# A change to a kernel

A Trainium2 kernel in raw Bass. Each change is traced through the code before it is run; then its result is given, and at the end why.

## The inputs

From the reference program:

~~~python
D_MODEL = 1024
BATCH = 1
SEQ = 2048
DEPTH = 1
DEC_BATCH = 8
DEC_SEQ = 8
PAST_LEN = 8192
PAGE_SIZE = 128
HEAD_DIM = 64
H_A = 8
Q_LORA = 384
KV_LORA = 256
QK_NOPE = 64
QK_ROPE = 32
V_HEAD = 64
H_B = 4
DILATED_PATTERNS = ((128, 1), (512, 4), (2048, 16))
WIN_MAX = 2048
ROT_DIM = HEAD_DIM // 4
H_C = 4
N_MEM = 256
MIX_A = H_A * V_HEAD
MIX_B = H_B * HEAD_DIM
MIX_C = H_C * HEAD_DIM
MIX_WIDTH = MIX_A + MIX_B + MIX_C
ROPE_THETA = 500000.0
EPS = 1e-6
Q_BLOCK = 128
ATT_SCALE = HEAD_DIM ** -0.5
MLA_SCALE = (QK_NOPE + QK_ROPE) ** -0.5
PROJ_SIZES = (Q_LORA, KV_LORA, QK_ROPE, MIX_B, MIX_B, MIX_B, MIX_C, MIX_WIDTH)
D_PROJ = sum(PROJ_SIZES)
SPLIT_POINTS = tuple(int(c) for c in np.cumsum(PROJ_SIZES)[:-1])
kernel_name = 'hymba_mla_dilated_memxattn_decode_step'
_drawn_inputs = setup_inputs
def setup_inputs(seed: int = 0) -> dict:
    key = jax.random.key(seed)
    ks = jax.random.split(key, 21)
    n_pages = PAST_LEN // PAGE_SIZE
    n_used = DEC_BATCH * n_pages
    n_pool = n_used + n_used // 4
    buf_len = min(WIN_MAX, PAST_LEN)
    def normal(k, shape, scale=1.0):
        return jax.random.normal(k, shape, jnp.float32) * scale
    def gain(k, n):
        return 1.0 + normal(k, (DEPTH, n), 0.01)
    page_table = jax.random.permutation(ks[5], n_pool)[:n_used].reshape(DEC_BATCH, n_pages).astype(jnp.int32)
    return {
        'x_prompt': normal(ks[0], (BATCH, SEQ, D_MODEL)),
        'x_sample': normal(ks[1], (DEC_BATCH, DEC_SEQ, D_MODEL)),
        'mem_prompt': normal(ks[2], (BATCH, N_MEM, D_MODEL)),
        'cache_ckv': normal(ks[3], (DEPTH, n_pool, PAGE_SIZE, KV_LORA)),
        'cache_krope': normal(ks[4], (DEPTH, n_pool, PAGE_SIZE, QK_ROPE)),
        'page_table': page_table,
        'cache_win_k': normal(ks[6], (DEPTH, DEC_BATCH, buf_len, H_B, HEAD_DIM)),
        'cache_win_v': normal(ks[7], (DEPTH, DEC_BATCH, buf_len, H_B, HEAD_DIM)),
        'cache_mem_k': normal(ks[8], (DEPTH, DEC_BATCH, N_MEM, H_C, HEAD_DIM)),
        'cache_mem_v': normal(ks[9], (DEPTH, DEC_BATCH, N_MEM, H_C, HEAD_DIM)),
        'norm_in': gain(ks[10], D_MODEL),
        'w_in': normal(ks[11], (DEPTH, D_MODEL, D_PROJ), D_MODEL ** -0.5),
        'q_a_norm': gain(ks[12], Q_LORA),
        'w_uq': normal(ks[13], (DEPTH, Q_LORA, H_A, QK_NOPE + QK_ROPE), Q_LORA ** -0.5),
        'kv_a_norm': gain(ks[14], KV_LORA),
        'w_uk': normal(ks[15], (DEPTH, KV_LORA, H_A, QK_NOPE), KV_LORA ** -0.5),
        'w_uv': normal(ks[16], (DEPTH, KV_LORA, H_A, V_HEAD), KV_LORA ** -0.5),
        'mem_norm': gain(ks[17], D_MODEL),
        'w_mem_kv': normal(ks[18], (DEPTH, D_MODEL, 2 * MIX_C), D_MODEL ** -0.5),
        'w_out': normal(ks[19], (DEPTH, MIX_WIDTH, D_MODEL), MIX_WIDTH ** -0.5),
        'norm_final': 1.0 + normal(ks[20], (D_MODEL,), 0.01),
    }
def setup_inputs(seed=0):
    import zlib
    import numpy as np
    out = dict(_drawn_inputs(seed))
    spreads = {}
    factors = {'cache_ckv': 7.248,
     'cache_krope': 8.0,
     'norm_in': 5.728,
     'q_a_norm': 8.0,
     'kv_a_norm': 5.792,
     'mem_norm': 5.769,
     'norm_final': 5.872}
    for name, (base, spread) in spreads.items():
        noise = np.random.default_rng([zlib.crc32(name.encode()), seed]).standard_normal(out[name].shape)
        drawn = base * np.exp(spread * noise) if base else spread * noise
        out[name] = jnp.asarray(drawn.astype(out[name].dtype))
    for name, factor in factors.items():
        out[name] = (out[name] * factor).astype(out[name].dtype)
    return out
~~~

## The kernel

This version passes the check below. Parts that the changes do not touch are left out, as marked.

~~~python
from contextlib import ExitStack
import numpy as np
import concourse.bass as bass
from concourse import mybir
F32 = mybir.dt.float32
F32R = mybir.dt.float32r
I32 = mybir.dt.int32
ALU = mybir.AluOpType
ACT = mybir.ActivationFunctionType
AXX = mybir.AxisListType.X
P = 128
D = 1024
DK = D // P
SEQ = 2048
NT_PROMPT = SEQ // P
DEC_B, DEC_T = 8, 8
# ... lines 17 to 19 left out
H_A, NOPE, ROPE, VH = 8, 64, 32, 64
QL, KVL = 384, 256
H_B, H_C, HD = 4, 4, 64
# ... lines 23 to 32 left out
CHUNKS = [(0, QL + ROPE), (QL + ROPE, KVL + 256), (QL + ROPE + KVL + 256, 512), (QL + ROPE + KVL + 256 + 512, 256)]
# ... lines 34 to 36 left out
class Buffers:
# ... lines 38 to 40 left out
    def sb(self, name, shape, dt=F32):
        return self.stack.enter_context(self.nc.sbuf_tensor(f"{self.prefix}_{name}", shape, dt, side=self.side))
    def ps(self, name, shape):
        return self.stack.enter_context(self.nc.psum_tensor(f"{self.prefix}_{name}", shape, F32))
    def sem(self, name):
        self.sems.append(self.nc.alloc_semaphore(f"{self.prefix}_{name}"))
# ... lines 47 to 52 left out
    (lh, ll), (rh, rl) = lhs, rhs
    pe.matmul(out, lh, rh, start=start, stop=False)
    pe.matmul(out, lh, rl, start=False, stop=False)
    return pe.matmul(out, ll, rh, start=False, stop=stop)
def input_projection(nc, io, in_rms, mkT, mv):
    RAW = 3
    with ExitStack() as stack:
# ... lines 60 to 70 left out
        rows = b.sb("rows", [P, 2, D])
# ... lines 72 to 78 left out
        kr = b.sb("kr", [P, 2, ROPE])
# ... lines 80 to 112 left out
        def _(sp):
# ... lines 114 to 140 left out
            def store(n, u):
                sp.wait_ge(rope_done, n + 3)
                sp.wait_ge(act_evac, NC * n + 2 * NC)
                t = bass.ds(n * P, P)
                sp.dma_start(io["ckv_out"][t, :], ckv[:, u, :]).then_inc(stored, 16)
                sp.dma_start(io["kr_out"][t, :], kr[:, u, :]).then_inc(stored, 16)
                sp.dma_start(io["wk_out"][t, :].rearrange("t (h d) -> t h d", d=HD), qkb[:, u, H_B:, :]).then_inc(stored, 16)
                sp.dma_start(io["wv_out"][t, :], vb[:, u, :]).then_inc(stored, 16)
                sp.wait_ge(stored, n * 64 + 64)
                sp.sem_inc(staging_free, 1)
# ... lines 151 to 169 left out
        def _(pool):
            def store(n, u):
                t = bass.ds(n * P, P)
                dst = io["featT"].rearrange("(f p) t -> p f t", p=P)
                for g in range(3):
                    pool.wait_ge(tr_evac, n * 3 + g + 3)
                    if g == 1:
                        pool.dma_start(dst[:, 4:7, t], featT[:, g, 0:3, :]).then_inc(featT_stored, 16)
                        pool.dma_start(io["featT"][FB_KR * P:FB_KR * P + ROPE, t], featT[0:ROPE, g, 3, :]).then_inc(featT_stored, 16)
                    else:
                        pool.dma_start(dst[:, 4 * g:4 * g + 4, t], featT[:, g, :, :]).then_inc(featT_stored, 16)
                pool.wait_ge(featT_stored, n * 64 + 64)
                pool.sem_inc(featT_free, 3)
# ... lines 183 to 321 left out
        def _(pe):
            pe.sem_inc(proj_done, 2 * NC)
            def project(n, u, c):
# ... lines 325 to 329 left out
                c0, width = CHUNKS[c]
# ... lines 331 to 356 left out
            def first(c, k):
                c0, width = CHUNKS[c]
# ... lines 359 to 385 left out
class Host:
    CH, CW = 512, 256
# ... lines 388 to 395 left out
        self.qn_raw, self.qr_raw = (self.buf[:, SEQ + 2 * k * self.CW:SEQ + 2 * (k + 1) * self.CW].rearrange("p (u t) -> p u t", u=2) for k in range(2))
        self.first_loaded = b.sem("first_loaded")
class LatentWeights:
    CH = 512
# ... lines 400 to 415 left out
def prompt_windows_and_memory(nc, io, mkT, mv, ahead):
    REC = 256 + 2 * H_B
    NBUF, PART = 4, SEQ // 4
    with ExitStack() as stack:
# ... lines 420 to 430 left out
        bias = b.sb("bias", [P, 2, H_B])
# ... lines 432 to 436 left out
        part = b.sb("part", [P, NBUF, 3, H_B])
# ... lines 438 to 445 left out
        back = b.ps("back", [P, 512])
        consts, loaded, x_first, x_rest = b.sem("consts"), b.sem("loaded"), b.sem("x_first"), b.sem("x_rest")
        staged, scores_done, masked, biased, exp_done = (
# ... lines 449 to 501 left out
        def _(sp):
# ... lines 503 to 510 left out
            def load_ahead(w):
# ... lines 512 to 514 left out
                elif 5 <= w < 5 + SEQ // PART:
                    for dst, f in ((qT, FB_QB), (kT, FB_KB)):
                        part = slice((w - 5) * PART, (w - 4) * PART)
# ... lines 518 to 521 left out
            def slot(w, i, q, s, seg, stages, first):
                if 0 in stages and seg != "mem":
# ... lines 524 to 526 left out
                    for j in range(n):
                        at = 2 - n + j
# ... lines 529 to 563 left out
        def _(pool):
# ... lines 565 to 577 left out
            def split_ahead(step):
# ... lines 579 to 596 left out
                elif step < 6 + 2 * ahead.QK:
                    k, low = divmod(step - 6, 2)
# ... lines 599 to 711 left out
        def _(dve):
# ... lines 713 to 716 left out
            def slot(w, i, q, s, seg, stages, first):
                base = s * NT_PROMPT
                if 0 in stages:
# ... lines 720 to 735 left out
                    dve.tensor_scalar(bias[:, u, :], rec[:, q, 0, 256:256 + H_B], -ATT_SCALE, None, ALU.mult).then_inc(biased, 1)
                    if seg == "d1":
# ... lines 738 to 740 left out
                        dve.tensor_tensor(drop[:, q, :, :], maxima,
                                          top[:].rearrange("p (o h) -> p o h", o=1).broadcast_to([P, 3, H_B]), ALU.subtract).then_inc(dropped, 1)
# ... lines 743 to 756 left out
                if 2 in stages:
# ... lines 758 to 762 left out
                    if seg in ("d16", "d4"):
                        dve.tensor_copy(rec[:, qv, 0, 0:256], back[:, 0:256]).then_inc(result_done, 1)
# ... lines 765 to 777 left out
        rows = H_A * DEC_T
# ... lines 779 to 784 left out
class PromptState:
    CH = 512
    def __init__(self, b):
        self.val = b.sb("val", [P, NT_PROMPT, H_A, VH])
        self.kr_parts = b.sb("kr_parts", [P, SEQ], F32R)
# ... lines 790 to 793 left out
def prompt_latent_projections(nc, io, prompt, sample, ahead, host):
    CH = 512
# ... lines 796 to 804 left out
    Q = H_A * DEC_T
    by_head = lambda ap: ap.rearrange("p s (h t) -> p h s t", t=DEC_T)
    QK, KK = QL // P, KVL // P
    with ExitStack() as stack:
# ... lines 809 to 816 left out
        kr_parts = prompt.kr_parts
# ... lines 818 to 867 left out
        def _(sp):
# ... lines 869 to 880 left out
            for c in range(NCK):
                cols = slice(c * CH, (c + 1) * CH)
# ... lines 883 to 899 left out
                if c == NCK - 1:
# ... lines 901 to 905 left out
                    sp.dma_start(host.qn_raw[:, 0, :], io["mla_qn"][0:P, 0:host.CW]).then_inc(host.first_loaded, 16)
                    sp.dma_start(host.qr_raw[:, 0, :], io["mla_qr"][0:P, 0:host.CW]).then_inc(host.first_loaded, 16)
                sp.dma_start(io["mla_k"].rearrange("(g p) t -> p g t", p=P)[:, :, cols], k_nope[:]).then_inc(k_stored, 16)
# ... lines 909 to 913 left out
                sp.dma_start(io["mla_qn"].rearrange("(g p) t -> p g t", p=P)[:, :, cols], q_nope[:]).then_inc(qn_stored, 16)
        @block.gpsimd
        def _(pool):
# ... lines 917 to 934 left out
            for k in range(2):
                half = slice(k * SEQ // 2, (k + 1) * SEQ // 2)
                pool.tensor_copy(kr_parts[:, half], kr_raw[k]).then_inc(kr_high, 1)
                pool.wait_ge(kr_high, k + 1)
                for n, g in enumerate((1, 3)):
                    rest = slice(ROPE * g, ROPE * g + ROPE)
                    pool.tensor_tensor(kr_parts[rest, half], kr_raw[k][rest, :], kr_parts[rest, half].bitcast(F32), ALU.subtract).then_inc(kr_low, 1)
                    pool.wait_ge(kr_low, 2 * k + n + 1)
        @block.tensor
        def _(pe):
            def side_step(what, k):
# ... lines 946 to 960 left out
                elif what == "score":
                    pe.wait_ge(latent_kept, 2)
                    pe.wait_ge(q_rotated, 4)
                    for s in range(DEC_B):
                        mine = slice(s * DEC_T, (s + 1) * DEC_T)
# ... lines 966 to 1061 left out
        def _(dve):
            def split_ckv(c):
                dve.wait_ge(ckv_high, c + 1)
                dve.tensor_tensor(ckv_lo[:], ckv_raw[:], ckv_hi[:].bitcast(F32), ALU.subtract).then_inc(ckv_low, 1)
            def split_cq(c):
                dve.wait_ge(cq_high, c + 1)
                dve.tensor_tensor(cq_lo[:], cq_raw[:], cq_hi[:].bitcast(F32), ALU.subtract).then_inc(cq_low, 1)
# ... lines 1069 to 1071 left out
            def side_step(what, k):
# ... lines 1073 to 1083 left out
                elif what == "score":
# ... lines 1085 to 1090 left out
                    dve.tensor_tensor(p_new[:], p_new[:], by_new(top_new[:]), ALU.subtract).then_inc(new_link, 1)
                elif what == "turn":
                    dve.wait_ge(new_exp, 1)
                    dve.tensor_reduce(total[0:Q, :], p_new[:], AXX, ALU.add).then_inc(new_summed, 1)
# ... lines 1095 to 1098 left out
            for c in range(NCK):
# ... lines 1100 to 1104 left out
                cols = slice(c * CH, (c + 1) * CH)
                for i in range(PER):
# ... lines 1107 to 1118 left out
                    elif i < OUTS_V + OUTS_K:
# ... lines 1120 to 1122 left out
                    else:
# ... lines 1124 to 1129 left out
                        dve.tensor_tensor(turned_cos[:], src, cos[:, cols], ALU.mult).then_inc(dve_kept, 1)
                        dve.wait_ge(halves_swapped, n + 1)
                        dve.tensor_tensor(turned_sin[:], swapped[:], sin[:, cols], ALU.mult).then_inc(rope_parts, 1)
# ... lines 1133 to 1139 left out
def prompt_latent_attention(nc, io, prompt, sample, host):
    QB = 2
    CW = QB * P
    CH = 512
    NI = SEQ // CW
    UNITS = [(m, i) for m in range(H_A // 2) for i in (range(NI) if m % 2 == 0 else reversed(range(NI)))]
    NU = len(UNITS)
    def key_blocks(i, j):
        return QB * i + j + 1
    def width(u, j, c):
        return min(CH, key_blocks(UNITS[u][1], j) * P - c * CH)
    def chunks(i, j):
        return -(-key_blocks(i, j) * P // CH)
    STEPS_OF_SCORES = [(u, j, c) for u, (m, i) in enumerate(UNITS) for j in range(QB) for c in range(chunks(i, j))]
    SCORES = [(u, j, c, s) for u, j, c in STEPS_OF_SCORES for s in range(2)]
    PAIRS = [i + 1 for m, i in UNITS]
    first_of = {}
    for k, (u, j, c) in enumerate(STEPS_OF_SCORES):
        first_of.setdefault(u, k)
    unit_end = [first_of.get(u + 1, len(STEPS_OF_SCORES)) for u in range(NU)]
    score_at = {entry: n for n, entry in enumerate(SCORES)}
    rows_of_chunks = [(u, j) for u, (m, i) in enumerate(UNITS) for j in range(QB) if chunks(i, j) > 1]
    row_of_chunks = {row: n for n, row in enumerate(rows_of_chunks)}
    def groups(u):
        return -(-PAIRS[u] // 2)
    GROUPS = [(u, list(range(2 * g, min(2 * g + 2, PAIRS[u])))) for u in range(NU) for g in range(groups(u))]
    slots_of = [sum(2 * groups(v) for v in range(u)) for u in range(NU + 1)]
    SCORED_AHEAD = 2
    def scored_by(t):
        for u in range(NU):
            end = slots_of[u] - SCORED_AHEAD
            if t < end:
# ... lines 1172 to 1177 stand in the diff
            nonlocal k
# ... lines 1179 to 1206 stand in the diff
    pair_at = {(u, p): sum(PAIRS[:u]) + p for u in range(NU) for p in range(PAIRS[u])}
    def turns_until(r):
        return sum(what == "turn" for what, u, p in ring[:r])
    def last_turn(u):
        return ring_at["turn", u, PAIRS[u] - 1]
# ... lines 1212 to 1218 stand in the diff
        turned_into = [half[:].rearrange("p (a b) t -> p a b t", a=2)[:, a, :, :] for half in (prompt.q_nope, prompt.k_nope) for a in range(2)]
        RING = len(turned_into)
        outT = b.sb("outT", [P, 2, CW])
        out = b.sb("out", [P, 2, QB, 2, VH])
# ... lines 1223 to 1230 stand in the diff
        scores = b.ps("scores", [P, 3, CH])
        turned = b.ps("turned", [P, 2, 2, CH])
        outs = b.ps("outs", [P, CH])
        consts, k_loaded, q_loaded0, q_loaded1 = (b.sem(n) for n in ("consts", "k_loaded", "q_loaded0", "q_loaded1"))
        q_loaded = (q_loaded0, q_loaded1)
        q_high, q_ready, k_high, k_ready, padded = (b.sem(n) for n in ("q_high", "q_ready", "k_high", "k_ready", "padded"))
        first_q_high, first_q_ready, first_k_high, first_k_ready = (
            b.sem(n) for n in ("first_q_high", "first_q_ready", "first_k_high", "first_k_ready"))
        scores_done, masked, biased, exp_done = (b.sem(n) for n in ("scores_done", "masked", "biased", "exp_done"))
# ... lines 1240 to 1247 left out
        def _(sp):
            def load_q(u):
                m, i = UNITS[u]
                cols = slice(i * CW, (i + 1) * CW)
                if u == 2:
                    sp.wait_ge(first_q_ready, 2)
                elif u > 2:
                    sp.wait_ge(q_ready, 2 * (u - 2))
                if u == 6:
                    sp.wait_ge(prompt.qn_stored, 16 * SEQ // CH)
                    sp.wait_ge(prompt.qr_last_stored, 64)
                sp.dma_start(qn_raw[:, u % 2, :], io["mla_qn"][m * P:(m + 1) * P, cols]).then_inc(q_loaded[u % 2], 16)
                sp.dma_start(qr_raw[:, u % 2, :], io["mla_qr"][m * P:(m + 1) * P, cols]).then_inc(q_loaded[u % 2], 16)
            def load_first_k(c):
                cols = slice(c * CH, (c + 1) * CH)
                if c == SEQ // CH - 1:
                    sp.wait_ge(prompt.k_stored, 16 * SEQ // CH)
                sp.dma_start(k_raw[:, cols], io["mla_k"][0:P, cols]).then_inc(first_k_loaded[c], 16)
            def load_k(m):
                if m == 1:
                    sp.wait_ge(first_k_ready, 4)
                else:
                    sp.wait_ge(k_ready, 4 * (m - 1))
                sp.dma_start(k_raw[:], io["mla_k"][m * P:(m + 1) * P, :]).then_inc(k_loaded, 16)
            def store(u):
                m, i = UNITS[u]
# ... lines 1274 to 1308 stand in the diff
                    pool.wait_ge(scores_done, 2 * unit_end[NI * (m - 1) - 1])
                cols = slice(c * CH, (c + 1) * CH)
                pool.tensor_copy(k_hi[:, m % 2, cols], k_raw[:, cols]).then_inc(k_high, 1)
                pool.wait_ge(k_high, 4 * (m - 1) + c + 1)
                pool.tensor_tensor(k_lo[:, m % 2, cols], k_raw[:, cols], k_hi[:, m % 2, cols].bitcast(F32), ALU.subtract).then_inc(k_ready, 1)
            pool.wait_ge(padded, 1)
            for u in range(1, NU):
                split_q(u)
                if u % NI in (5, 6) and u // NI + 1 < H_A // 2:
                    for c in (0, 1) if u % NI == 5 else (2, 3):
                        split_k(u // NI + 1, c)
# ... lines 1320 to 1322 left out
            pool.wait_ge(k_ready, 4 * (H_A // 2 - 1))
            pool.indirect_dma_start(host.page, None, ckv_rows, rows).then_inc(host.page_loaded, 16)
            pool.wait_ge(q_ready, 2 * (NU - 1))
            pool.indirect_dma_start(host.page_kr, None, kr_rows, rows).then_inc(host.page_kr_loaded, 16)
        @block.tensor
        def _(pe):
            def score(k):
                u, j, c = STEPS_OF_SCORES[k]
                m, i = UNITS[u]
                if j == 0 and c == 0:
                    if u == 0:
                        pe.wait_ge(first_q_ready, 2)
                    else:
                        pe.wait_ge(q_ready, 2 * u)
                if m == 0:
                    pe.wait_ge(first_k_ready, c + 1)
                elif u % NI == 0:
# ... lines 1340 to 1348 stand in the diff
                        if a == 0 and at >= 3:
                            pe.wait_ge(masked, at - 2)
                        rows = slice(64 * s, 64 * s + 64)
                        mm = pe.matmul(scores[:, at % 3, 0:n], lhs[rows, :], rhs[rows, :], start=a == 0, stop=a == len(parts) - 1)
                        if a == len(parts) - 1:
                            mm.then_inc(scores_done, 1)
            def slot_free(r):
                if r >= 2:
                    pe.wait_ge(turned_act, turns_until(r - 1))
                    pe.wait_ge(turned_dve, r - 1)
            def turn(u, p):
                i = UNITS[u][1]
                r = ring_at["turn", u, p]
                if r == 0:
                    pe.wait_ge(consts, 16)
                pe.wait_ge(exp_done, 2 * QB * (u + 1))
                slot_free(r)
                for kb in range(2):
                    at = 2 * p + kb
                    for w in range(2 * QB):
                        s, j = divmod(w, QB)
                        src = at
                        if at >= key_blocks(i, j):
# ... lines 1372 to 1374 left out
                        for lane in range(2):
                            rows = slice(64 * lane, 64 * lane + 64)
                            mm = pe.transpose(turned[:, r % 2, lane, (kb * 2 * QB + w) * 64:(kb * 2 * QB + w + 1) * 64],
                                              probs[rows, u % 2, w, src * P:(src + 1) * P], ident[rows, rows])
                mm.then_inc(ring_done, 1)
            def value(u, p):
                m, i = UNITS[u]
                g, r = pair_at[u, p], ring_at["turn", u, p]
# ... lines 1383 to 1386 left out
                for kb in range(2):
                    at = 2 * p + kb
                    q0 = max(0, at - QB * i) * P
                    for s in range(2):
                        mm = pe.matmul(outs[64 * s:64 * s + 64, q0:CW], val[:, at, 2 * m + s, :],
                                       turned_into[g % RING][:, kb, s * CW + q0:(s + 1) * CW], start=at == 0, stop=at == 2 * PAIRS[u] - 1)
                mm.then_inc(pv_done, 1)
            def back(u):
                r = ring_at["back", u, 0]
                pe.wait_ge(out_kept, u + 1)
                slot_free(r)
                for j in range(QB):
                    mm = pe.transpose(turned[:, r % 2, 0, j * P:(j + 1) * P], outT[:, u % 2, j * P:(j + 1) * P], ident)
                mm.then_inc(ring_done, 1)
            for what, a, p in STEPS:
                if what == "score":
                    score(a)
                elif what == "turn":
                    turn(a, p)
                elif what == "value":
                    value(a, p)
                else:
                    back(a)
        def kept_lanes(u, p, lane):
            g, r = pair_at[u, p], ring_at["turn", u, p]
            dst = turned_into[g % RING].rearrange("p b (j l) -> p (b j) l", l=P)[:, :, 64 * lane:64 * lane + 64]
            return dst, turned[:, r % 2, lane, :].rearrange("p (m l) -> p m l", l=64)
        @block.scalar
        def _(act):
            def cast_first_k(c):
                cols = slice(c * CH, (c + 1) * CH)
# ... lines 1418 to 1424 stand in the diff
                    act.wait_ge(masked, score_at[u, j, 0, s] + 1)
                row = probs[:, u % 2, w, 0:key_blocks(UNITS[u][1], j) * P]
                act.activation(row, row, ACT.Exp, bias=bias[:, at:at + 1], scale=-1.0, accum_out=total[:, at:at + 1]).then_inc(exp_done, 1)
            def keep_turned(u, p):
                g, r = pair_at[u, p], ring_at["turn", u, p]
                act.wait_ge(ring_done, r + 1)
                if g == 0:
                    act.wait_ge(prompt.qn_stored, 16 * SEQ // CH)
# ... lines 1433 to 1437 left out
                act.activation(dst, src, ACT.Copy).then_inc(turned_act, 1)
            def keep_out(u):
                act.wait_ge(pv_done, pair_at[u, PAIRS[u] - 1] + 1)
                if u >= 2:
                    act.wait_ge(ring_done, ring_at["back", u - 2, 0] + 1)
                act.activation(outT[:, u % 2, :], outs[:, 0:CW], ACT.Copy).then_inc(out_kept, 1)
            act.wait_ge(host.first_loaded, 48)
# ... lines 1445 to 1463 stand in the diff
        def _(dve):
            def split_first_k(c):
                cols = slice(c * CH, (c + 1) * CH)
                dve.wait_ge(first_k_high, c + 1)
                dve.tensor_tensor(k_lo[:, 0, cols], k_raw[:, cols], k_hi[:, 0, cols].bitcast(F32), ALU.subtract).then_inc(first_k_ready, 1)
# ... lines 1469 to 1486 stand in the diff
                if g == 0:
                    dve.wait_ge(prompt.qn_stored, 16 * SEQ // CH)
                if g == 2:
                    dve.wait_ge(prompt.k_stored, 16 * SEQ // CH)
                if g >= RING:
                    dve.wait_ge(pv_done, g - RING + 1)
# ... lines 1493 to 1499 stand in the diff
                dve.wait_ge(ring_done, r + 1)
                if u >= 2:
                    dve.wait_ge(stored[u % 2], 16 * (u // 2))
                dve.tensor_tensor(out[:, u % 2, :, :, :].rearrange("p j s d -> p (j s) d"),
                                  turned[:, r % 2, 0, 0:QB * P].rearrange("p (w d) -> p w d", d=VH),
                                  inv[:, rows].rearrange("p (w o) -> p w o", o=1).broadcast_to([P, 2 * QB, VH]), ALU.mult).then_inc(turned_dve, 1)
            dve.wait_ge(padded, 1)
            for n, (hi, lo, raw) in enumerate(((qn_hi, qn_lo, qn_raw), (qr_hi, qr_lo, qr_raw))):
# ... lines 1508 to 1510 left out
                dve.tensor_tensor(lo[:, 0, :], raw[:, 0, :], hi[:, 0, :].bitcast(F32), ALU.subtract).then_inc(first_q_ready, 1)
            dve.wait_ge(masks, 16)
            for what, a, p in STEPS:
                if what == "score":
                    u, j, c = STEPS_OF_SCORES[a]
# ... lines 1516 to 1519 left out
                elif what == "turn":
                    keep_turned(a, p)
                elif what == "back":
# ... lines 1523 to 1533 left out
        self.junk, self.y, self.rows = spare[:, D:], self.raw[0], self.pairs[1]
# ... lines 1535 to 1540 left out
def sample_attention(nc, io, sample, late, host):
    GK = 8 * PAGE
    NG = PAST // GK
    NP = DEC_B * NG
    Q = H_A * DEC_T
    W = H_B * DEC_T
    AHEAD = late.PAGES_AHEAD
# ... lines 1548 to 1569 left out
    M = GK // P
# ... lines 1571 to 1573 left out
    with ExitStack() as stack:
# ... lines 1575 to 1580 left out
        kr = b.sb("kr", [P, AHEAD, M * ROPE])
# ... lines 1582 to 1588 left out
        part = b.sb("part", [P, NP])
        swap = b.sb("swap", [P, P])
        other = b.sb("other", [P, 2, DEC_B])
        low, den, share = (b.sb(n, [P, DEC_B]) for n in ("low", "den", "share"))
# ... lines 1593 to 1622 left out
        scores_done, max_done, biased, exp_done, p_done, pT_dve, pT_act, pv_done, total_done, acc_done = (
            b.sem(n) for n in ("scores_done", "max_done", "biased", "exp_done", "p_done", "pT_dve", "pT_act", "pv_done", "total_done", "acc_done"))
# ... lines 1625 to 1634 left out
        PAST_LINKS, WIN_LINKS = 9, 13
        K_LOADS, V_LOADS = (DEC_T + 2) * 16, (DEC_T + 3) * 16
        @block.sync
        def _(sp):
# ... lines 1639 to 1654 left out
            for s in range(DEC_B):
# ... lines 1656 to 1658 left out
                else:
                    sp.wait_ge(scores_done, item_of["rest", s - 2, 1] + 1)
# ... lines 1661 to 1686 left out
        def _(pool):
# ... lines 1688 to 1697 left out
            for n in range(1, NP):
# ... lines 1699 to 1706 left out
                pool.indirect_dma_start(kr[:, u, :], None, kr_rows, rows).then_inc(kr_loaded[u], 16)
# ... lines 1708 to 1714 left out
            pool.tensor_tensor(late.x_lo[:], late.x, late.x_hi[:].bitcast(F32), ALU.subtract).then_inc(late.x_low, 1)
            pool.wait_ge(mem_scaled, DEC_B)
            for h in range(H_B):
                rows, cols = slice(Q + h * DEC_T, Q + (h + 1) * DEC_T), slice(h * HD, (h + 1) * HD)
                pool.dma_start(mix[:, :, MIX_A + 256 + h * HD:MIX_A + 256 + (h + 1) * HD], acc_win[rows, 1, :, cols]).then_inc(win_stored, 16)
            pool.wait_ge(win_dve, DEC_B)
            for h in range(H_B):
                rows, cols = slice(h * DEC_T, (h + 1) * DEC_T), slice(h * HD, (h + 1) * HD)
                pool.dma_start(mix[:, :, MIX_A + h * HD:MIX_A + (h + 1) * HD], acc_win[rows, 0, :, cols]).then_inc(win_stored, 16)
# ... lines 1724 to 1732 left out
        def _(pe):
# ... lines 1734 to 1751 left out
            def score(n):
# ... lines 1753 to 1758 left out
                if kind == "win":
# ... lines 1760 to 1763 left out
                    mm.then_inc(scores_done, 1)
                    return
                if kind == "rest":
# ... lines 1767 to 1771 left out
                    mm.then_inc(scores_done, 1)
# ... lines 1773 to 1783 left out
                mm.then_inc(scores_done, 1)
# ... lines 1785 to 1812 left out
            def value(n):
# ... lines 1814 to 1825 left out
                values = v_rows[:, s % 2, :, :] if kind == "win" else slots[past_of(n) % AHEAD]
# ... lines 1827 to 1845 left out
            swap_stats(slice(LAST, DEC_B)).then_inc(swapped, 1)
# ... lines 1847 to 1858 left out
        def _(act):
            def keep_keys(n, c):
                act.wait_ge(k_turned, 4 * n + 2 * c + 1)
                if n >= 2:
                    act.wait_ge(scores_done, n - 1)
# ... lines 1864 to 1869 left out
            def exponentials(n):
                kind, s, g = ITEMS[n]
                u = n % 2
                act.wait_ge(biased, n + 1)
                if kind != "past":
                    row = probs[:, u, :, :].rearrange("p j k -> p (j k)")[:, 0:REST if kind == "rest" else 512]
                    act.activation(row, row, ACT.Exp, bias=nb_win[:, g, s:s + 1], scale=ATT_SCALE, accum_out=total_win[:, g, s:s + 1]).then_inc(exp_done, 1)
                    return
                l = past_of(n)
                act.activation(shrink[:, l:l + 1], nb[:, s, g:g + 1], ACT.Exp, bias=nb[:, s, g + 1:g + 2], scale=-1.0)
                if n >= 2:
                    act.wait_ge(p_done, n - 1)
                act.activation(probs[:, u, :, :].rearrange("p j k -> p (j k)"), scores[:, u, :], ACT.Exp, bias=nb[:, s, g + 1:g + 2],
                               scale=MLA_SCALE, accum_out=part[:, l:l + 1]).then_inc(exp_done, 1)
# ... lines 1884 to 1910 left out
        def _(dve):
# ... lines 1912 to 1914 left out
            def keep_keys(n, c):
                dve.wait_ge(k_turned, 4 * n + 2 * c + 2)
                if n >= 2:
                    dve.wait_ge(scores_done, n - 1)
                dve.tensor_copy(lanes_of(n, c, 1), turned_of(n, c, 1)).then_inc(k_dve, 1)
            def turn_rope(n):
# ... lines 1921 to 1924 left out
                if n >= 2:
                    dve.wait_ge(scores_done, past_item[n - 2] + 1)
                dve.transpose(krT[:, n % 2, :], kr[:, n % AHEAD, :] if n else host.page_kr).then_inc(kr_turned, 1)
            def maxima(n):
                kind, s, g = ITEMS[n]
                u = n % 2
                dve.wait_ge(scores_done, n + 1)
                if kind != "past":
# ... lines 1933 to 1938 left out
                    dve.tensor_scalar(nb_win[:, g, s:s + 1], gmax[:, u:u + 1], -ATT_SCALE, None, ALU.mult).then_inc(biased, 1)
# ... lines 1940 to 1973 left out
            def keep_latent(c, some, j):
                cols = slice(some[0] * DEC_T, (some[-1] + 1) * DEC_T)
# ... lines 1976 to 1983 left out
            def past_falls(some, across, k):
# ... lines 1985 to 1987 left out
                at = k * PAST_LINKS
# ... lines 1989 to 1991 left out
            def past_shares(some, across, k):
                at = k * PAST_LINKS
# ... lines 1994 to 2020 left out
            def combine(s):
                mine = acc_win[0:W, 0, s, 0:KVL]
# ... lines 2023 to 2065 left out
def output_projection(nc, io, in_rms, late):
    with ExitStack() as stack:
# ... lines 2068 to 2073 left out
        x_raw, junk, out, rows = late.x, late.junk, late.y, late.rows
# ... lines 2075 to 2093 left out
        W = 2 * DK - 1
# ... lines 2095 to 2188 left out
        def _(dve):
# ... lines 2190 to 2212 left out
            def slot(n, k, u, front=True, ahead=True, back=True, split=True, last=False):
# ... lines 2214 to 2225 left out
                if back:
                    w = 1 - u
                    dve.wait_ge(rows_loaded[w], k * 16 + 16 * u)
                    for c in range(2):
                        dve.wait_ge(y_done, n * 2 + c + 2)
                        part = rows[:, w, c * 512:(c + 1) * 512]
# ... lines 2232 to 2241 left out
        def _(pe):
# ... lines 2243 to 2245 left out
            def gates(n, c):
# ... lines 2247 to 2249 left out
                cols = slice(c * 512, (c + 1) * 512)
# ... lines 2251 to 2253 left out
            def turn(n):
# ... lines 2255 to 2260 left out
            def project(n, u, between=None):
                pe.wait_ge(low_done, n * 2 + 4)
                pe.wait_ge(w_low, W)
                for c in range(2):
# ... lines 2265 to 2267 left out
                    cols = slice(c * 512, (c + 1) * 512)
# ... lines 2269 to 2274 left out
            for k in range(DK):
                if k:
                    pe.wait_ge(w_low, k)
                for c in range(2):
                    cols = slice(c * 512, (c + 1) * 512)
# ... lines 2280 to 2323 left out
def window_multiplicity():
    rows = [16 * (16 * g + p % 16) + p // 16 for g in range(6) for p in range(P)] + list(range(1536, WIN + DEC_T))
    mult = np.zeros((DEC_T, len(rows)), np.float32)
    at = {r: j for j, r in enumerate(rows)}
# ... lines 2328 to 2350 left out
OUTS = {"y_out": (TOK, D), "ckv_out": (TOK, KVL), "kr_out": (TOK, ROPE), "wk_out": (TOK, 256), "wv_out": (TOK, 256),
        "mk_out": (NMEM, 256), "mv_out": (NMEM, 256)}
def kernel(x_prompt, x_sample, mem_prompt, cache_ckv, cache_krope, page_table, cache_win_k, cache_win_v,
# ... lines 2354 to 2391 left out
    y, ckv, kr, wk, wv, mk, mvo = (np.asarray(res[n]) for n in OUTS)
# ... lines 2393 to 2399 left out
~~~

## The check

Each version is built for the chip and then run in the instruction-level simulator with its race detector on. The run must end, and the outputs must be finite and agree with the reference within bounds. A version can fail by a data race, a semaphore race, a deadlock, NaN or inf, wrong values, a read of memory that it has not written, or a refusal by the build. The simulator fills memory that was never written with NaN and refuses most reads of bytes that still belong to an earlier tile. The race detector takes semaphore waits and drains, with what follows from them, as order. Queue order serves between TensorE's matmuls and transposes, except in the row-tile case below; on another engine it does not order a compute instruction's write after an earlier compute instruction's read, whatever the distance. It also counts as data races, when nothing orders them, two engines on one PSUM bank and 32-partition quadrant, reads included; two matmuls from different row tiles of one tiling mode into one bank and quadrant; and two Pool instructions in which different Q7 cores both read or both write the same 16 partitions, the cores being counted from each operand's start partition. A wait on an engine's compute instruction covers its earlier compute instructions. Most reads of SBUF or PSUM bytes last written under another tensor's name are refused, padding included.

## Change 1, to the kernel above

~~~diff
--- before.py
+++ after.py
@@ -1172,6 +1172,7 @@
                 begin = slots_of[u - 1] - SCORED_AHEAD
                 return unit_end[u] - (unit_end[u] - first_of[u]) * (end - t) // (end - begin)
         return len(STEPS_OF_SCORES)
+    PLACES = {2: ("ttbvv", "ttsbvv", "ttsbvvs", "ttsbvsvs", "tstsbvsvs"), 1: ("tbv", "tsbv", "tsbvs", "tssbvs", "tssbvss")}
     def order():
         k = 0
         def scores_until(end):
@@ -1179,28 +1180,27 @@
             while k < end:
                 yield ("score", k, 0)
                 k += 1
-        def values_of(group):
-            u, both = group
-            for a in both:
-                yield ("value", u, a)
         yield from scores_until(scored_by(0))
-        back = None
-        for n, (u, both) in enumerate(GROUPS):
-            for a in both:
-                yield ("turn", u, a)
-            yield from scores_until(scored_by(2 * n + 1))
-            if back is not None:
-                yield ("back", back, 0)
-                back = None
-            if n:
-                yield from values_of(GROUPS[n - 1])
-                if GROUPS[n - 1][0] != u:
-                    back = GROUPS[n - 1][0]
-            yield from scores_until(scored_by(2 * n + 2))
-        if back is not None:
-            yield ("back", back, 0)
-        yield from values_of(GROUPS[-1])
-        yield ("back", NU - 1, 0)
+        backs = []
+        for n in range(len(GROUPS) + 1):
+            turns = [(u, p) for u, both in GROUPS[n:n + 1] for p in both]
+            values = [(u, p) for u, both in GROUPS[n - 1:n] for p in both] if n else []
+            end = min(scored_by(2 * n + 2), len(STEPS_OF_SCORES))
+            for what in PLACES[max(len(turns), len(values))][min(end - k, 4)]:
+                if what == "t" and turns:
+                    yield ("turn", *turns.pop(0))
+                elif what == "s":
+                    yield from scores_until(min(k + 1, end))
+                elif what == "b":
+                    yield from (("back", u, 0) for u in backs)
+                    backs = []
+                elif what == "v" and values:
+                    u, p = values.pop(0)
+                    yield ("value", u, p)
+                    if p == PAIRS[u] - 1:
+                        backs.append(u)
+            yield from scores_until(end)
+        yield from (("back", u, 0) for u in backs)
     STEPS = list(order())
     ring = [(what, u, p) for what, u, p in STEPS if what in ("turn", "back")]
     ring_at = {s: r for r, s in enumerate(ring)}
@@ -1212,7 +1212,8 @@
     with ExitStack() as stack:
         b = Buffers(nc, stack, "mla")
         qn_raw, qr_raw, k_raw = host.qn_raw, host.qr_raw, host.k_raw
-        qn_hi, qn_lo, qr_hi, qr_lo = (b.sb(n, [P, 2, CW], F32R) for n in ("qn_hi", "qn_lo", "qr_hi", "qr_lo"))
+        QBUF = 3
+        qn_hi, qn_lo, qr_hi, qr_lo = (b.sb(n, [P, QBUF, CW], F32R) for n in ("qn_hi", "qn_lo", "qr_hi", "qr_lo"))
         k_hi, k_lo = (b.sb(n, [P, 2, SEQ], F32R) for n in ("k_hi", "k_lo"))
         val, kr_parts = prompt.val, prompt.kr_parts
         probs = b.sb("probs", [P, 2, 2 * QB, SEQ])
@@ -1223,8 +1224,9 @@
         mask = b.sb("mask", [P, CH])
         zero = b.sb("zero", [P, 1])
         ident = host.ident
-        NR = NU * QB * 2
-        lowest = b.sb("lowest", [P, NR, SEQ // CH])
+        NR = 8 * QB * 2
+        LOWS = NR // 2
+        lowest = b.sb("lowest", [P, LOWS, SEQ // CH])
         bias = b.sb("bias", [P, NR])
         total = b.sb("total", [P, NR])
         inv = b.sb("inv", [P, NR])
@@ -1274,35 +1276,37 @@
                 sp.wait_ge(turned_dve, ring_at["back", u, 0] + 1)
                 rows = io["mix"][i * CW:(i + 1) * CW, m * P:(m + 1) * P].rearrange("(j p) d -> p j d", p=P)
                 sp.dma_start(rows, out[:, u % 2, :, :, :].rearrange("p j s d -> p j (s d)")).then_inc(stored[u % 2], 16)
-            AFTER = 4
             sp.dma_start(mask[:], io["mla_mask"]).then_inc(masks, 16)
             sp.dma_start(ident, io["ident"]).then_inc(consts, 16)
             load_q(1)
             for c in range(1, SEQ // CH):
                 load_first_k(c)
-            for u in range(2, NU):
-                load_q(u)
-                if u % NI == 5 and u // NI + 1 < H_A // 2:
-                    load_k(u // NI + 1)
-                if u >= AFTER:
-                    store(u - AFTER)
-            for u in range(NU - AFTER, NU):
-                store(u)
+            load_q(2)
+            for what, a, p in STEPS:
+                if what == "score" and STEPS_OF_SCORES[a][1:] == (0, 0):
+                    u = STEPS_OF_SCORES[a][0] + 2
+                    if 2 < u < NU:
+                        load_q(u)
+                    if u % NI == 5 and u // NI + 1 < H_A // 2:
+                        load_k(u // NI + 1)
+                elif what == "back":
+                    store(a)
             for s in range(2):
                 sp.wait_ge(stored[s], 16 * (NU // 2))
         @block.gpsimd
         def _(pool):
             pool.memset(zero[:], 0.0).then_inc(padded, 1)
             def split_q(u):
+                v = u % QBUF
                 pool.wait_ge(q_loaded[u % 2], 32 * (u // 2 + u % 2))
-                if u >= 2:
-                    pool.wait_ge(scores_done, 2 * unit_end[u - 2])
-                pool.tensor_copy(qn_hi[:, u % 2, :], qn_raw[:, u % 2, :]).then_inc(q_high, 1)
-                pool.tensor_copy(qr_hi[:, u % 2, :], qr_raw[:, u % 2, :]).then_inc(q_high, 1)
+                if u >= QBUF:
+                    pool.wait_ge(scores_done, 2 * unit_end[u - QBUF])
+                pool.tensor_copy(qn_hi[:, v, :], qn_raw[:, u % 2, :]).then_inc(q_high, 1)
+                pool.tensor_copy(qr_hi[:, v, :], qr_raw[:, u % 2, :]).then_inc(q_high, 1)
                 pool.wait_ge(q_high, 2 * u - 1)
-                pool.tensor_tensor(qn_lo[:, u % 2, :], qn_raw[:, u % 2, :], qn_hi[:, u % 2, :].bitcast(F32), ALU.subtract).then_inc(q_ready, 1)
+                pool.tensor_tensor(qn_lo[:, v, :], qn_raw[:, u % 2, :], qn_hi[:, v, :].bitcast(F32), ALU.subtract).then_inc(q_ready, 1)
                 pool.wait_ge(q_high, 2 * u)
-                pool.tensor_tensor(qr_lo[:, u % 2, :], qr_raw[:, u % 2, :], qr_hi[:, u % 2, :].bitcast(F32), ALU.subtract).then_inc(q_ready, 1)
+                pool.tensor_tensor(qr_lo[:, v, :], qr_raw[:, u % 2, :], qr_hi[:, v, :].bitcast(F32), ALU.subtract).then_inc(q_ready, 1)
             def split_k(m, c):
                 pool.wait_ge(k_loaded, 16 * m)
                 if m >= 2:
@@ -1340,9 +1344,9 @@
                     pe.wait_ge(k_ready, 4 * (m - 1) + c + 1)
                 n = width(u, j, c)
                 mine, cols = slice(j * P, (j + 1) * P), slice(c * CH, c * CH + n)
-                parts = ((qn_hi[:, u % 2, mine], k_hi[:, m % 2, cols]), (qr_hi[:, u % 2, mine], kr_parts[:, cols]),
-                         (qn_hi[:, u % 2, mine], k_lo[:, m % 2, cols]), (qn_lo[:, u % 2, mine], k_hi[:, m % 2, cols]),
-                         (qr_lo[:, u % 2, mine], kr_parts[:, cols]))
+                nh, nl, rh, rl = (part[:, u % QBUF, mine] for part in (qn_hi, qn_lo, qr_hi, qr_lo))
+                kh, kl, kr = k_hi[:, m % 2, cols], k_lo[:, m % 2, cols], kr_parts[:, cols]
+                parts = ((nh, kh), (rh, kr), (nh, kl), (nl, kh), (rl, kr))
                 for a, (lhs, rhs) in enumerate(parts):
                     for s in range(2):
                         at = 2 * k + s
@@ -1418,7 +1422,7 @@
                 act.wait_ge(first_k_loaded[c], 16 if c else 48)
                 act.activation(k_hi[:, 0, cols], k_raw[:, cols], ACT.Copy).then_inc(first_k_high, 1)
             def exponentials(u, j, s):
-                at, w = (u * QB + j) * 2 + s, s * QB + j
+                at, w = ((u * QB + j) * 2 + s) % NR, s * QB + j
                 if (u, j) in row_of_chunks:
                     act.wait_ge(biased, row_of_chunks[u, j] + 1)
                 else:
@@ -1445,19 +1449,22 @@
             act.activation(qn_hi[:, 0, :], qn_raw[:, 0, :], ACT.Copy).then_inc(first_q_high, 1)
             cast_first_k(0)
             act.activation(qr_hi[:, 0, :], qr_raw[:, 0, :], ACT.Copy).then_inc(first_q_high, 1)
+            waiting = []
             for what, a, p in STEPS:
                 if what == "score":
                     u, j, c = STEPS_OF_SCORES[a]
                     if j == 0 and c == 0 and u in CHUNK_BEHIND:
                         cast_first_k(CHUNK_BEHIND[u])
-                    for s in range(2):
-                        if c == 0 and (u or j):
-                            exponentials(*((u, j - 1, s) if j else (u - 1, QB - 1, s)))
-                    if a == len(STEPS_OF_SCORES) - 1:
-                        for s in range(2):
-                            exponentials(u, j, s)
+                    if waiting:
+                        exponentials(*waiting.pop(0))
+                    if c == chunks(UNITS[u][1], j) - 1:
+                        waiting.extend([(u, j, 0), (u, j, 1)])
                 elif what == "turn":
+                    while waiting and waiting[0][0] <= a:
+                        exponentials(*waiting.pop(0))
                     keep_turned(a, p)
+                    if waiting:
+                        exponentials(*waiting.pop(0))
                 elif what == "value" and p == PAIRS[a] - 1:
                     keep_out(a)
         @block.vector
@@ -1469,18 +1476,18 @@
             def keep_scores(n):
                 u, j, c, s = SCORES[n]
                 i = UNITS[u][1]
-                at, w, wide = (u * QB + j) * 2 + s, s * QB + j, width(u, j, c)
+                at, w, wide = ((u * QB + j) * 2 + s) % NR, s * QB + j, width(u, j, c)
                 if j == 0 and c == 0 and s == 0 and u >= 2:
                     dve.wait_ge(ring_done, last_turn(u - 2) + 1)
                 dve.wait_ge(scores_done, n + 1)
                 last = c == chunks(i, j) - 1
                 add = mask[:, CH - wide:] if last else zero[:].broadcast_to([P, CH])
-                low = bias[:, at:at + 1] if chunks(i, j) == 1 else lowest[:, at, c:c + 1]
+                low = bias[:, at:at + 1] if chunks(i, j) == 1 else lowest[:, at % LOWS, c:c + 1]
                 dve.tensor_tensor_reduce(probs[:, u % 2, w, c * CH:c * CH + wide], scores[:, n % 3, 0:wide], add, -MLA_SCALE, -LOWEST,
                                          ALU.add, ALU.min, low).then_inc(masked, 1)
                 if last and c and s:
                     dve.wait_ge(masked, n + 1)
-                    dve.tensor_reduce(bias[:, at - 1:at + 1], lowest[:, at - 1:at + 1, 0:c + 1], AXX, ALU.min).then_inc(biased, 1)
+                    dve.tensor_reduce(bias[:, at - 1:at + 1], lowest[:, at % LOWS - 1:at % LOWS + 1, 0:c + 1], AXX, ALU.min).then_inc(biased, 1)
             def keep_turned(u, p):
                 g, r = pair_at[u, p], ring_at["turn", u, p]
                 dve.wait_ge(ring_done, r + 1)
@@ -1493,7 +1500,7 @@
                 dst, src = kept_lanes(u, p, 1)
                 dve.tensor_copy(dst, src).then_inc(turned_dve, 1)
             def finish(u):
-                r, rows = ring_at["back", u, 0], slice(2 * QB * u, 2 * QB * (u + 1))
+                r, rows = ring_at["back", u, 0], slice(2 * QB * u % NR, 2 * QB * u % NR + 2 * QB)
                 dve.wait_ge(exp_done, 2 * QB * (u + 1))
                 dve.reciprocal(inv[:, rows], total[:, rows]).then_inc(inverted, 1)
                 dve.wait_ge(inverted, u + 1)
~~~

### Trace

1. Hunks in order.
- `PLACES` and `order()`: the issue order of score, turn, back and value steps.
- `QBUF = 3`: `qn_hi`, `qn_lo`, `qr_hi`, `qr_lo` get three slots.
- `NR = 32`, `LOWS = 16`: `lowest`, `bias`, `total`, `inv` become rings.
- SP: loads and stores follow `STEPS`.
- Pool `split_q`: slot `u % QBUF`, scores wait three units back.
- PE `score`: the same five products, indexed by `u % QBUF`.
- Act: a `waiting` list of exponentials.
- DVE: ring indices in `keep_scores` and `finish`.

2. Python of `order()`. `PAIRS` is 1..8, 8..1, and so on; NU = 32. `groups` gives 1,1,2,2,3,3,4,4, so `slots_of` starts 0,2,4,8,12,18,24,32,40. `scored_by(0)` falls to u=2 (begin 0, end 2) and returns `first_of[2]`: units 0 and 1 come first. n=0 scores unit 2, n=1 and n=2 unit 3, n=3 and n=4 unit 4, n=5..7 unit 5. `scored_by` never decreases, so `end - k >= 0`. Index i of each `PLACES` tuple holds i letters `s`; each string has all the t and v needed; `scores_until(end)` adds any excess. At n = len(GROUPS) there are no turns, one value group remains, and the last back follows. Every step is emitted once.

3. Ring order. All t precede b and b precedes v in every string. back(0) stands in n=2, back(1) in n=3, back(2) in n=5, as under the removed loop. The sequence of turn, back and value is unchanged, so `turns_until`, `pair_at`, the `outs` handoff and `slot_free` keep their counts. Only scores move among them.

4. Does "tstsbvsvs" put a score of unit v before the last turn of v-2, whose end DVE awaits? `keep_scores` has `dve.wait_ge(ring_done, last_turn(u - 2) + 1)`. Iteration slots_of[v-1]/2 - 1 holds the last group of v-2, and k there starts at exactly `first_of[v]`. So the situation does arise: turn, score (v,0,0), last turn.
PE issues that score at entries 2k and 2k+1, needing `masked` 2k-2 and 2k-1; DVE has already given 2k. PE then reaches the last turn r. `slot_free(r)` needs `turned_dve >= r - 1`, items 0..r-2, and DVE kept even r-1 before blocking. `turned_act` needs only turns below r-1. `exp_done` for v-2 was met before the first turn. The turn completes and releases DVE. A second score step there would stick at `masked >= 2k+1`, but every string has at most one s before the second t. Single-turn groups begin with t. No cycle.

5. Act. `waiting` is first in, first out in (u, j, s) order, so `exp_done` counts four per unit as before. At a turn of unit a, `while waiting and waiting[0][0] <= a` empties that unit before `keep_turned`; all its scores precede, since unit a is scored at least one iteration earlier. In the case of step 4, Act meets the score, pops an older row if any, then appends only if that step is the last chunk of its row. At the last turn it keeps the turn before popping a row of v, and `ring_done` has then released DVE. The last turns empty the list at NU-1. The cast in `CHUNK_BEHIND` still precedes the pop in its step.

6. SP loads. `load_q(u)` is placed at the first score of u-2: u=3 at unit 1, u=5 at unit 3, the last u=31 at unit 29. Its wait `q_ready >= 2 * (u - 2)` covers the split that read raw slot u%2. `load_k` comes at u=5, 13, 21; u=29 fails the bound.
`load_k(1)` now precedes back(0): n=1 against n=2. It waits on `first_k_ready` 4. If store(0) is behind it, does `finish(2)`, waiting on `stored[0]` 16 at n=5, deadlock? The key of chunk 3 in `CHUNK_BEHIND` is left out. In the version before, store(1) stood behind the same load, and finish(3) at n=7 needed it; a key of 6 would put DVE's split at n=8, behind that finish, so passing implies a key at or below 5. Unit 5 has 2 rows of 3 chunks, two steps in n=5: "ttsbvvs" puts its first score before b. The cast and split, at that score, then precede back(2) and SP moves on.

7. Pool behind that load: `split_q(5)`, then `split_k(1, 0)` and `(1, 1)` on `k_loaded` 16, then `split_q(6)`. q of unit 6 is not needed until n=8. For m=2, `load_k(2)` at unit 11 waits `k_ready` 4, already needed by unit 8; `split_k` waits unit 7's scores. It closes. Each later store is placed at its own back, whose DVE part precedes `finish(u+2)`.

8. Query slots. u=1 and 2 write unused slots; u=3 overwrites slot 0 after `scores_done >= 2 * unit_end[0]`. That also covers reads of the hi halves by DVE and Pool, because PE waited `first_q_ready` 2 or `q_ready` 2u before those matmuls. A middle case: u=17 goes into slot 2 after unit 14. The `q_high` targets 2u-1 and 2u still match two casts per u from 1. PE's five pairs keep their order and their start and stop flags; operands keep F32R and partition 0 or 64.

9. Rings. `bias` repeats after eight units. The Act read of unit u is in `exp_done`, awaited by turn(u), whose `ring_done` DVE awaits before unit u+2. `total`: Act rewrites at u+8 after `masked` or `biased` of that unit, which cover the earlier `finish(u)` read on DVE. `inv`: could reciprocal(u+8) overtake the DVE multiply of u as an unordered write after a read on one engine? The multiply increments `turned_dve`; PE waits on it in later `slot_free`, and DVE awaits later `ring_done` before finish(u+8). Ordered.

10. `lowest` repeats after four units. Its reader `tensor_reduce` increments `biased`, which Act awaits, then `exp_done`, turn(u), `ring_done`, awaited at u+2. s=1 makes `at` odd, so `at % LOWS - 1:at % LOWS + 1` is a legal pair; columns 0:c+1 were all written. finish(8) takes rows 0:4, finish(7) 28:32, within 32. The Trainium skill's VectorE page says the DRAIN after every DVE op does not secure a same-engine read after a write; the waits `masked` n+1 and `inverted` u+1 remain for those.

11. PSUM: `scores` three banks, `turned` four, `outs` one; unchanged. The skill's PSUM page makes any two engines on one bank and quadrant a collision. The `scores` bank is rewritten only after `masked` at-2, `turned` after both keepers, and the conditions around `outs` keep their order.

12. Space per partition: queries grow 4 x 1024 = 4096 bytes. `lowest` falls 2048 to 256, and three arrays fall 512 to 128: 2944 saved. Net growth is 1152 bytes. The total cannot be formed from the printed lines.

13. Weighing. The riskiest new access is DVE's first write of `probs` for v when its score is issued before the last turn of v-2; the `last_turn(u - 2) + 1` wait orders it, and the single s before the second t keeps it live. The remaining doubts are the unprinted space total and the chunk schedule. The forecast is a pass.

Verdict before the run: it passes the check (chance of passing: 87 in 100).

### Result

The version passed the check. It also gave the right result on a Trainium2 chip.

## Why change 1 passed

A near version failed with a data race:

~~~text
RaceCondition: Single-core race (core 0)
WRITE(mla_total) without proper synchronization with prior op READ(mla_total) which is DVE instruction #1841, but this WRITE is only synchronized with DVE instructions through #1838.
Prior Instruction I-13433 : DVE Reciprocal wait:S[mla_exp_done]>=56 out=[dt.float32@mla_inv_set+4:[[16, 128], [1, 4]]] in=[dt.float32@mla_total_set+4:[[16, 128], [1, 4]]]  update:S[mla_inverted]++1
[cut]
~~~

From that version to this one:

~~~diff
--- before.py
+++ after.py
@@ -1225,6 +1225,7 @@
         zero = b.sb("zero", [P, 1])
         ident = host.ident
-        NR = 4 * QB * 2
-        lowest = b.sb("lowest", [P, NR, SEQ // CH])
+        NR = 8 * QB * 2
+        LOWS = NR // 2
+        lowest = b.sb("lowest", [P, LOWS, SEQ // CH])
         bias = b.sb("bias", [P, NR])
         total = b.sb("total", [P, NR])
@@ -1482,10 +1483,10 @@
                 last = c == chunks(i, j) - 1
                 add = mask[:, CH - wide:] if last else zero[:].broadcast_to([P, CH])
-                low = bias[:, at:at + 1] if chunks(i, j) == 1 else lowest[:, at, c:c + 1]
+                low = bias[:, at:at + 1] if chunks(i, j) == 1 else lowest[:, at % LOWS, c:c + 1]
                 dve.tensor_tensor_reduce(probs[:, u % 2, w, c * CH:c * CH + wide], scores[:, n % 3, 0:wide], add, -MLA_SCALE, -LOWEST,
                                          ALU.add, ALU.min, low).then_inc(masked, 1)
                 if last and c and s:
                     dve.wait_ge(masked, n + 1)
-                    dve.tensor_reduce(bias[:, at - 1:at + 1], lowest[:, at - 1:at + 1, 0:c + 1], AXX, ALU.min).then_inc(biased, 1)
+                    dve.tensor_reduce(bias[:, at - 1:at + 1], lowest[:, at % LOWS - 1:at % LOWS + 1, 0:c + 1], AXX, ALU.min).then_inc(biased, 1)
             def keep_turned(u, p):
                 g, r = pair_at[u, p], ring_at["turn", u, p]
~~~

The place most easily broken is the reuse of `total`. ScalarE writes it through `accum_out=total[:, at:at + 1]`, and `finish(u)` on VectorE reads it. No ScalarE wait is placed for that read. Just before the write, ScalarE waits on `masked` or `biased` of the unit being written, which covers earlier VectorE instructions.

The near message shows the limit. `exp_done>=56` is `finish(13)`, and `+4` is 4·13 % 16. With `NR = 4 * QB * 2` = 16, unit 17 writes the same entries. The schedule gives unit 15's group the string "ttsbvvs", for one turn, two values and two score steps. Unit 17's first score step therefore precedes back(13). Its `masked` count does not cover the later reciprocal, so the likely writer is the exponential of unit 17. The message agrees: the write is synchronized only through #1838, the read is #1841.

`NR = 8 * QB * 2` = 32 moves the reuse to unit u+8. A unit v is first scored in the last group of v-2, and back(u) comes two groups after u's last, no later than the last group of u+2. Scores of u+4 can precede back(u); those of u+5 and later cannot.

`lowest` has 16 entries in both versions: through `NR` in the near one, through `LOWS` in this one. The rule, that a wait covers an engine's earlier instructions only, comes from the check's text and the message.

The trace in hindsight. The forecast was right. One claim in step 4 is false: "So the situation does arise". Only "tstsbvsvs" puts a score before a second turn, and it needs four score steps in an iteration with two turns or two values. Only units 2 and 18 get four steps in one iteration, and those iterations have one turn and at most one value, so they take "tssbvss". The liveness argument of steps 4 and 5 was therefore not needed. Step 9 decided it: "after `masked` or `biased` of that unit, which cover the earlier `finish(u)` read on DVE" names the right protection. It left out the distance: the sentence holds at eight units and fails at four, as recounted from `scored_by` and "ttsbvvs". Step 13 instead ranked as riskiest the `probs` write of step 4, in an order that this schedule never issues. Step 6 inferred the chunk key at or below 5 from left-out lines, and step 12 could not form the space total; the pass settles that this build fits and that the run ends.

To carry over. When a per-unit array becomes a ring in a kernel that scores ahead, count how many units ahead the writer's wait can run before the last reader's instruction is issued, and compare it with the ring's length in units.
